# A change to a kernel

A Trainium2 kernel in raw Bass. Each change is traced through the code before it is run; then its result is given, and at the end why.

## The inputs

From the reference program:

~~~python
D_MODEL = 1024
BATCH = 1
SEQ = 256
DEPTH = 1
MEM_LEN = 256
NSA_HEAD_DIM = 64
NSA_WIDTH = D_MODEL // 2
NSA_HEADS = NSA_WIDTH // NSA_HEAD_DIM
NSA_KV_GROUPS = 2
NSA_Q_PER_KV = NSA_HEADS // NSA_KV_GROUPS
CMP_BLOCK = 32
CMP_STRIDE = 16
CMP_HIDDEN = 2 * NSA_HEAD_DIM
SLC_BLOCK = 64
SLC_TOPN = 16
SLC_QBLOCK = 64
WIN = 512
WIN_QBLOCK = 128
FORCE_SCORE = 1e4
HG_DK = 128
HG_DV = HG_DK
HG_HEADS = (D_MODEL - NSA_WIDTH) // HG_DK
HG_CHUNK = 64
XA_HEADS = 4
XA_HEAD_DIM = D_MODEL // XA_HEADS
PEER_HEADS = 8
PEER_NKEYS = 128
PEER_N_EXPERTS = PEER_NKEYS * PEER_NKEYS
PEER_DKEY = 128
PEER_TOPK = 16
PEER_TOKEN_BLOCK = 128
IN_SPLITS = (NSA_WIDTH,) + (NSA_KV_GROUPS * NSA_HEAD_DIM,) * 6 + (NSA_HEADS * 3,) + (HG_HEADS * HG_DK, HG_HEADS * HG_DK, HG_HEADS * HG_DV, HG_HEADS * HG_DV)
IN_COLS = sum(IN_SPLITS)
LN_EPS = 1e-5
NEG_INF = -1e30
DEEPNORM_ALPHA = (2.0 * DEPTH) ** 0.25
DEEPNORM_BETA = (8.0 * DEPTH) ** -0.25
_drawn_inputs = setup_inputs
def setup_inputs(seed: int = 0) -> dict:
    key = jax.random.key(seed)
    ks = jax.random.split(key, 18)
    def nrm(k, shape, scale):
        return jax.random.normal(k, shape, jnp.float32) * scale
    D = D_MODEL
    return {
        'x': nrm(ks[0], (BATCH, SEQ, D), 1.0),
        'mem': nrm(ks[1], (BATCH, MEM_LEN, D), 1.0),
        'w_in': nrm(ks[2], (DEPTH, D, IN_COLS), D ** -0.5),
        'cmp_pos': nrm(ks[3], (DEPTH, 2, CMP_BLOCK, NSA_HEAD_DIM), 0.1),
        'cmp_w1': nrm(ks[4], (DEPTH, 2, CMP_BLOCK * NSA_HEAD_DIM, CMP_HIDDEN), (CMP_BLOCK * NSA_HEAD_DIM) ** -0.5),
        'cmp_w2': nrm(ks[5], (DEPTH, 2, CMP_HIDDEN, NSA_HEAD_DIM), CMP_HIDDEN ** -0.5),
        'hgrn_lb_logits': nrm(ks[6], (DEPTH + 1, HG_HEADS, HG_DK), 0.5),
        'hgrn_norm_w': 1.0 + nrm(ks[7], (DEPTH, HG_HEADS, HG_DV), 0.02),
        'w_out': nrm(ks[8], (DEPTH, D, D), D ** -0.5 * DEEPNORM_BETA),
        'xa_wq': nrm(ks[9], (DEPTH, D, D), D ** -0.5),
        'xa_wkv': nrm(ks[10], (DEPTH, D, 2 * D), D ** -0.5),
        'xa_wo': nrm(ks[11], (DEPTH, D, D), D ** -0.5 * DEEPNORM_BETA),
        'peer_wq': nrm(ks[12], (DEPTH, D, PEER_HEADS * PEER_DKEY), D ** -0.5),
        'peer_subkeys': nrm(ks[13], (DEPTH, PEER_HEADS, 2, PEER_NKEYS, PEER_DKEY // 2), (PEER_DKEY // 2) ** -0.5),
        'peer_down': nrm(ks[14], (DEPTH, PEER_N_EXPERTS, D), D ** -0.5),
        'peer_up': nrm(ks[15], (DEPTH, PEER_N_EXPERTS, D), DEEPNORM_BETA),
        'ln_g': 1.0 + nrm(ks[16], (DEPTH, 3, D), 0.02),
        'ln_b': nrm(ks[17], (DEPTH, 3, D), 0.02),
    }
def setup_inputs(seed=0):
    import zlib
    import numpy as np
    out = dict(_drawn_inputs(seed))
    spreads = {}
    factors = {'hgrn_norm_w': 3.239}
    for name, (base, spread) in spreads.items():
        noise = np.random.default_rng([zlib.crc32(name.encode()), seed]).standard_normal(out[name].shape)
        drawn = base * np.exp(spread * noise) if base else spread * noise
        out[name] = jnp.asarray(drawn.astype(out[name].dtype))
    for name, factor in factors.items():
        out[name] = (out[name] * factor).astype(out[name].dtype)
    return out
~~~

## The kernel

This version passes the check below. Parts that the changes do not touch are left out, as marked.

~~~python
import numpy as np
import concourse.bass as bass
import concourse.mybir as mybir
FP32 = mybir.dt.float32
F32R = mybir.dt.float32r
BF16 = mybir.dt.bfloat16
F16 = mybir.dt.float16
U32 = mybir.dt.uint32
U16 = mybir.dt.uint16
ACT = mybir.ActivationFunctionType
ALU = mybir.AluOpType
AX = mybir.AxisListType
P = 128
D = 1024
S = 256
NT = S // P
KD = D // P
HD = 64
NH = 8
G = 2
REP = NH // G
CB, CS = 32, 16
NC = (S - CB) // CS + 1
HH = 4
XH = 4
PH = 8
TOPK = 16
NK = 128
E_TILES = NK * NK // P
ALPHA = 2.0 ** 0.25
EPS = 1e-5
VG = 2 * P + 3 * NH
RUNS = [("kc", "T", 0, 1), ("vc", "T", 0, 1), ("ks", "T", 0, 1), ("kw", "T", 0, 1), ("q", "T", 0, 4),
# ... lines 34 to 36 left out
OUTPUT_TILES = {"wo": [(0, 0), (0, 2), (1, 0), (0, 4), (0, 6), (1, 2), (1, 4), (1, 6)],
                "xo": [(0, 0), (1, 0), (0, 2), (0, 4), (0, 6), (1, 2), (1, 4), (1, 6)]}
JOINT, CROSS_JOINT = 3, 6
def plan():
    tiles, at, use = [], {}, 0
# ... lines 42 to 54 left out
                k = 0
                while k < KD:
                    m = min(per, KD - k)
                    tiles.append((name, kind, i, k, m, cols, k == 0, k + m == KD, use))
                    k += m
                use += NT
    return tiles, at, use
TILES, AT, USES = plan()
N1 = len(TILES)
DEPTH = 4
EARLY = 8
FIRST, WARM = 2, 28
LAST = 4
RING = 5
GATE_SCALE = 2.0 ** 15
HALF = E_TILES // 2
TOK = 8
GROUPS = S // TOK
VECTOR_READS = ("wo", "xo")
def consumers():
    count, out = 0, []
    for name, kind, i, k0, m, cols, first, last, use in TILES:
        if first:
            if name in VECTOR_READS:
                for t in range(NT):
                    out.append((1, 2 * i + t + 1 if name == "wo" else 4 + i + 2 * t + 1))
                continue
            for _ in range(1 if kind == "T" else NT):
                count += 1
                out.append((0, count))
    return out
TAKEN = consumers()
def banks():
    where = []
    for name, kind, i, k0, m, cols, first, last, use in TILES:
        if first:
            for t in range(1 if kind == "T" else NT):
                home = {("wo", 0): 2, ("wo", 1): 4, ("xo", 1): 4}.get((name, i))
                where.append((use + t) % 2 if home is None else home + t)
    before = [max((v for v in range(u) if where[v] == where[u]), default=None) for u in range(len(where))]
    return where, before
BANK, BEFORE = banks()
FIRST_HALVES = [n for n, (name, *_, last, use) in enumerate(TILES) if name in VECTOR_READS and last]
UNITS = []
for pair in range(REP // 2):
    UNITS += [(b, pair, t) for b in range(2) for t in range(NT)] + [(2, pair, 0)]
XU = len(UNITS)
# ... lines 102 to 104 left out
    def gemm(k):
        nonlocal n
        for _ in range(k):
            out.append(("gemm", n))
            if AT["hf"] <= n < AT["hf"] + HH:
                out.append(("decay", n - AT["hf"]))
            n += 1
    def bare(k):
        nonlocal n
        for _ in range(k):
            out.append(("bare", n))
            if AT["hf"] <= n < AT["hf"] + HH:
                out.append(("decay", n - AT["hf"]))
            n += 1
# ... lines 119 to 125 left out
    last = XU - 1
# ... lines 127 to 163 left out
    late = range(n, n + 4)
# ... lines 165 to 171 left out
        first = n
# ... lines 173 to 196 left out
    gemm(1)
    out += [("route", 3), ("route", 4)]
    gemm(1)
    out += [("route", h) for h in range(5, PH)]
    return out
ORDER = order()
DOWN, UP = N1, N1 + E_TILES
ALL = N1 + 2 * E_TILES
POOL_FROM, POOL_TO = N1 - 4, N1 + 24
DECODE = 8
WIDE = range(48, 121)
def slot(n):
    return n % EARLY if n < N1 else (n - N1 + N1 % EARLY) % RING
def slots():
    held, count, before, arrived = {}, [0] * EARLY, [], []
    for n in range(ALL):
        q = slot(n)
        before.append(held.get(q))
        held[q] = n
        count[q] += 16 if n >= FIRST else 0
        arrived.append(count[q])
    return before, arrived
SLOT_BEFORE, ARRIVED = slots()
def hi_slot(n):
    q = (n - AT["xo"]) % (2 * DEPTH)
    if AT["xo"] <= n < N1 and q >= DEPTH:
        return q
    return n % DEPTH
def hi_slots():
    held, before = {q: AT["xo"] - 1 for q in range(DEPTH, 2 * DEPTH)}, []
    for n in range(ALL):
        before.append(held.get(hi_slot(n)))
        held[hi_slot(n)] = n
    return before
HI_BEFORE = hi_slots()
def table_order():
    out = []
    g = 0
    for j in range(E_TILES):
        out.append(("down", j))
        if j == 30:
            out.append(("softmax", 0))
        if j >= 22 and j % 2 == 0 and (j - 22) // 2 < DECODE:
            out.append(("decode", (j - 22) // 2))
        if j == 44:
            out.append(("index", 0))
        if 0 < g <= GROUPS and out[-2] == ("gates", g - 1):
            out.append(("apply", g - 1))
        if g < GROUPS and j >= HALF + g * 15 // 8:
            out.append(("gates", g))
            g += 1
        if j == E_TILES - 3:
            out += [("act", 0), ("act", 1)]
    out += [("act", 2), ("act", 3)]
    for j in range(E_TILES):
        out.append(("up", j) if j < E_TILES - LAST else ("last", j))
        while g < 2 * GROUPS and j >= (g - GROUPS) * 39 // 20:
            out.append(("gates", g))
            g += 1
        if j + 4 < E_TILES:
            out.append(("act", j + 4))
    assert g == 2 * GROUPS
    return out
TABLE_ORDER = table_order()
class Steps:
    def __init__(self, engine, semaphore):
        self.engine, self.semaphore, self.count = engine, semaphore, 0
    def __call__(self, instruction):
        instruction.then_inc(self.semaphore, 1)
        self.count += 1
        return self.count
    def wait(self, count=None):
        self.engine.wait_ge(self.semaphore, self.count if count is None else count)
def build(nc, a):
    from contextlib import ExitStack
    ctx = ExitStack()
    with ctx:
        base = -(-nc.sbuf_base // 32) * 32
        place = {"at": base}
        def sb(name, shape, dt=FP32, at=None):
            size = int(np.prod(shape[1:])) * {FP32: 4, F32R: 4, BF16: 2, F16: 2, U32: 4}[dt]
            size = -(-size // 32) * 32
            where = place["at"] if at is None else at
            if at is None:
                place["at"] += size
            return nc.alloc_sbuf_tensor_at(name, shape, dt, offset=where)
        def ps(name, shape, dt=FP32):
            return ctx.enter_context(nc.psum_tensor(name, shape, dt))
        def sem(name):
            return ctx.enter_context(nc.semaphore(name))
# ... lines 287 to 292 left out
        hi = [sb(f"hi{i}", [P, D], F32R) for i in range(DEPTH)]
        raw, lo = [], []
        def raw_slot(i):
            at = place["at"]
            raw.append(sb(f"raw{i}", [P, D]))
            lo.append(sb(f"lo{i}", [P, D], F32R, at=at))
        for i in range(RING):
            raw_slot(i)
        R_at = place["at"]
        H = sb("H", [P, E_TILES, S])
# ... lines 303 to 327 left out
        route_at = place["at"]
        place["at"] += 288
        iota = sb("iota", [P, NK, 2], F16)
        one2 = [sb(f"one2_{i}", [P, TOK // 2, NK, 2], F16) for i in range(2)]
        same1 = sb("same1", [P, TOK // 2, HALF, 2], F16)
        one1_hi = [sb(f"one1_hi{i}", [P, TOK // 2, HALF, 2], F16) for i in range(2)]
        one1_lo = [sb(f"one1_lo{i}", [P, TOK // 2, HALF, 2], F16) for i in range(2)]
        act_at = place["at"]
        place["at"] += 1024
        assert place["at"] <= nc.sbuf_usable_end, place["at"] - nc.sbuf_usable_end
        ln_last = sb("ln_last", [P, 2, D], at=B_at)
        act_hi_at = (late_at, late_at + 2048, B_at + 8192, B_at + 9216)
        act_lo_at = (late_at + 1024, act_at, B_at + 10240, B_at + 11264)
        a_hi = [sb(f"act_hi{i}", [P, S], F32R, at=act_hi_at[i]) for i in range(4)]
        a_lo = [sb(f"act_lo{i}", [P, S], F32R, at=act_lo_at[i]) for i in range(4)]
        place["at"] = R_at
        for i in range(RING, EARLY):
            raw_slot(i)
        o_at = place["at"]
        o_hi = sb("o_hi", [P, KD, S], F32R)
        o_lo = sb("o_lo", [P, KD, S], F32R)
        hi += [sb(f"hi{DEPTH + i}", [P, D], F32R, at=o_at + i * D * 4) for i in range(DEPTH)]
        ln_gb = sb("ln_gb", [P, 2, D])
        xk_at = place["at"]
        xk = sb("xk", [P, KD, S])
        xT = sb("xT", [P, KD, S], at=xk_at)
        xq_at = place["at"]
        xq = sb("xq", [P, KD, S])
        memT = sb("memT", [P, KD, S], at=xq_at)
        xv_at = place["at"]
        xv = sb("xv", [P, NT, D])
        hg_t = sb("hg_t", [P, NT, 512], at=xv_at)
        qT = sb("qT", [P, REP, S])
        kT = [sb(f"kT{i}", [P, S]) for i in range(2)]
# ... lines 362 to 397 left out
        QF = sb("QF", [P, HH, S])
        KB = sb("KB", [P, HH, S])
# ... lines 400 to 465 left out
        act_hi, act_lo = sem("act_hi"), sem("act_lo")
# ... lines 467 to 469 left out
        def unit(u):
            b, pair, t = UNITS[u]
            return b, pair, t, REP if b < 2 else G * NT * 2, P * (t + 1) if b < 2 else NC
        TURNED = (1, 2, 4, 6, 8, 10)
        def turned_out(i, b):
            return psG[i][:] if i < 2 else turned_bank(i)[:, b * 512:(b + 1) * 512]
        def turned_bank(i):
            return psT if i in (2, 5) else psO
        def pair_of(p):
            return (p_hi[:], p_lo[:]) if p == 0 else (o_hi[:, 2:4, :], o_lo[:, 2:4, :])
        def later_half(columns, L):
            return columns.rearrange("p (n b l) -> p n b l", b=2, l=L)[:, :, 1, :]
        def cross_half(h):
            return slice(h % 2 * 512, h % 2 * 512 + 512)
        @block.sync
        def _(sp):
            for i in range(4):
                part = slice(2 * i, 2 * i + 2)
                sp.dma_start(xT[:, part, :], a["xT"][:, part, :]).then_inc(x_in[i], 16)
                if i % 2 == 0:
                    half = slice(i * D // 4, (i + 2) * D // 4)
                    sp.dma_start(raw[0][:, half], a["w_stream"][0][:, half]).then_inc(first_in[i // 2], 16)
            for n in range(1, FIRST):
                for c in range(2):
                    half = slice(c * D // 2, (c + 1) * D // 2)
                    sp.dma_start(raw[n][:, half], a["w_stream"][n][:, half]).then_inc(first_in[2 * n + c], 16)
            for n in range(FIRST, ALL):
                if SLOT_BEFORE[n] is not None:
                    sp.wait_ge(tile_used, SLOT_BEFORE[n] + 1)
                src = a["w_stream"][n] if n < DOWN else a["down"][n - DOWN] if n < UP else a["up"][n - UP]
                sp.dma_start(raw[slot(n)][:], src).then_inc(raw_in[slot(n)], 16)
                if EARLY <= n < EARLY + 4:
                    kv, part = (n - EARLY) // 2, slice((n - EARLY) % 2 * CB // 4, ((n - EARLY) % 2 + 1) * CB // 4)
                    sp.dma_start(w1[:, kv, part, :], a["w1"][:, kv, part, :]).then_inc(w1_in, 16)
                if n == 16:
                    sp.dma_start(memT[:], a["memT"]).then_inc(mem_in, 16)
            for t in range(NT):
                for c, ready in ((0, half_ready), (1, norm_ready)):
                    cols = slice(c * 512, (c + 1) * 512)
                    sp.wait_ge(ready, 2 * NT + t + 1)
                    sp.dma_start(a["out"][t * P:(t + 1) * P, cols], x2[:, t, cols]).then_inc(out_done, 16)
            sp.wait_ge(out_done, 16 * 2 * NT)
        @block.gpsimd
        def _(pool):
            pool.memset(att[:], 0.0).then_inc(att_zero, 1)
            pool.wait_ge(hi_done, FIRST)
            for dst, name in ((ident, "ident"), (identb, "identb"), (causal, "causal"),
                              (cmp_mask, "cmp_mask"), (cmp_any, "cmp_any")):
                pool.dma_start(dst[:], a[name]).then_inc(const_in, 16)
            pool.dma_start(lb[:, 0:2, :], a["lb"]).then_inc(rec_in, 16)
            for dst, name in ((pos, "pos"), (w2, "w2")):
                pool.dma_start(dst[:], a[name]).then_inc(comp_in, 16)
            pool.wait_ge(act_took, 2)
            for g in range(G):
                for par in range(2):
                    pool.dma_start(kcp[par * HD:(par + 1) * HD, :, g, 0:S - par],
                                   kvc[g * HD:(g + 1) * HD, :, par:S]).then_inc(shift_in, 16)
            pool.dma_start(norm_w[:], a["norm_w"].broadcast_to([P, 512])).then_inc(norm_in, 16)
            pool.wait_ge(hidden_done, 1)
            pool.dma_start(level_mask[:], a["level_mask"]).then_inc(mask_in, 16)
            pool.dma_start(x_tok[:], a["x_tok"]).then_inc(xtok_in, 16)
            for i, name in enumerate(("ln_g", "ln_b")):
                pool.dma_start(ln_gb[:, i, :], a[name][0:1, :].broadcast_to([P, D])).then_inc(ln_in, 16)
            pool.wait_ge(norm_ready, NT)
            for i, name in enumerate(("ln_g", "ln_b")):
                pool.dma_start(ln_gb[:, i, :], a[name][1:2, :].broadcast_to([P, D])).then_inc(ln_in, 16)
            pool.dma_start(subk[:], a["subk"]).then_inc(subk_in, 16)
            for dst, name in ((iota16, "iota16"), (iota, "iota")):
                pool.dma_start(dst[:], a[name]).then_inc(subk_in, 16)
            pool.wait_ge(turn_lo, TURNED[5])
            for n in range(POOL_FROM, POOL_TO):
                pool.wait_ge(hi_done, n + 1)
                pool.tensor_tensor(lo[slot(n)][:], raw[slot(n)][:], hi[hi_slot(n)][:].bitcast(FP32), ALU.subtract)\
                    .then_inc(lo_pool, 1)
            pool.wait_ge(h_out, E_TILES)
            for i, name in enumerate(("ln_g", "ln_b")):
                pool.dma_start(ln_last[:, i, :], a[name][2:3, :].broadcast_to([P, D])).then_inc(ln_in, 16)
        @block.scalar
        def _(act):
            def split(n):
                act.wait_ge(raw_in[slot(n)], ARRIVED[n])
                if HI_BEFORE[n] is not None:
                    act.wait_ge(tile_used, HI_BEFORE[n] + 1)
                act.activation(hi[hi_slot(n)][:], raw[slot(n)][:], ACT.Copy).then_inc(hi_done, 1)
            def take(n):
                name, kind, i, k0, m, cols, first, last, use = TILES[n]
                if not last or name in VECTOR_READS:
                    return
                act.wait_ge(tile_used, n + 1)
                if kind == "T":
                    src = psG[use % 2][:, 0:S]
                    if name == "hf":
                        act.activation(Fa[:, i * S:(i + 1) * S], src, ACT.Tanh, scale=0.5).then_inc(act_took, 1)
                        return
                    dst = {"kc": kvc[:, 0, :], "vc": kvc[:, 1, :], "ks": kT[0][:], "kw": kT[1][:],
                           "q": qT[:, i % REP, :], "hq": hq[:, i % HH, :], "mk": xk[:, i, :], "xq": xq[:, i, :],
                           "pq": qryT[:, i, :]}[name]
                    act.activation(dst, src, ACT.Copy).then_inc(act_took, 1)
                    return
                for t in range(NT):
# ... lines 570 to 575 left out
                    elif name == "hv":
                        act.activation(hv[:, t, :], src, ACT.Copy).then_inc(act_took, 1)
                    elif name == "hg":
                        act.activation(hg[:, t, :], src, ACT.Copy)
                        act.activation(hg_t[:, t, :], src, ACT.Tanh, scale=0.5).then_inc(act_took, 1)
                    else:
                        act.activation(xv[:, t, i * 512:(i + 1) * 512], src, ACT.Copy).then_inc(act_took, 1)
            def exp_unit(u):
                b, g, t, heads, keys = unit(u)
# ... lines 585 to 591 left out
                for r in range(heads):
                    last = act.activation(probs[:, r * S:r * S + keys], psS[:, r * S:r * S + keys], ACT.Exp,
                                          bias=neg_max[:, u % 2, r:r + 1], scale=HD ** -0.5,
                                          accum_out=row_sum[:, u % 2, r:r + 1])
                last.then_inc(exp_done, 1)
            def take_probsT(u):
                b, g, t, heads, keys = unit(u)
                act.wait_ge(turned, u + 1)
                if u:
                    act.wait_ge(pv_done, u)
                if b == 2:
                    act.activation(probsT[0:NC, 0:heads * P], psT[0:NC, 0:heads * P], ACT.Copy).then_inc(probsT_ready, 1)
                else:
                    w = heads * P * (keys // P)
                    act.activation(probsT[:, 0:w], psT[:, 0:w], ACT.Copy).then_inc(probsT_ready, 1)
            def cross_exps(h):
                act.wait_ge(cross_max, h + 1)
                if h >= 2:
                    act.wait_ge(cross_turned, h - 1)
                else:
                    act.wait_ge(turned, XU)
                for t in range(NT):
                    at = h % 2 * 512 + t * S
                    last = act.activation(probs[:, at:at + S], psS[:, at:at + S], ACT.Exp,
                                          bias=neg_max[:, h % 2, t:t + 1], scale=(D // XH) ** -0.5,
                                          accum_out=row_sum[:, h % 2, t:t + 1])
                last.then_inc(cross_exp, 1)
            def cross_take(h):
                act.wait_ge(cross_turned, h + 1)
                if h >= 2:
                    act.wait_ge(cross_valued, h - 1)
                else:
                    act.wait_ge(pv_done, XU)
                act.activation(probsT[:, cross_half(h)], psT[:, 0:512], ACT.Copy).then_inc(cross_probsT, 1)
            for i in range(4):
                part = slice(2 * i, 2 * i + 2)
                act.wait_ge(x_in[i], 16)
                act.activation(o_hi[:, part, :], xT[:, part, :], ACT.Copy).then_inc(split_hi, 1)
                if i % 2 == 0:
                    half = slice(i * D // 4, (i + 2) * D // 4)
# ... lines 632 to 634 left out
            for n in range(1, FIRST):
                for c in range(2):
                    half = slice(c * D // 2, (c + 1) * D // 2)
                    act.wait_ge(first_in[2 * n + c], 16)
                    act.activation(hi[n][:, half], raw[n][:, half], ACT.Copy).then_inc((first_hi, hi_done)[c], 1)
            for n in range(FIRST, DEPTH):
                split(n)
            for what, i in ORDER:
                if what in ("gemm", "bare"):
                    take(i)
                    split(i + DEPTH)
                    if i == AT["hv"]:
                        act.wait_ge(mem_in, 16)
                        act.activation(b_hi, memT[:], ACT.Copy).then_inc(split_hi, 1)
                elif what == "blocks":
                    act.wait_ge(lb_max, 1)
                    act.activation(lb[:, 2:4, :], lb[:, 2:4, :], ACT.Exp).then_inc(lb_exp, 1)
                elif what == "hidden":
                    act.wait_ge(hidden_done, 1)
                    act.activation(parts[:], psM[:, 0:P], ACT.Copy).then_inc(parts_ready, 1)
                elif what == "gelu":
                    act.wait_ge(hidden_done, 2)
                    act.activation(hx[:], psM[:, P:P + 2 * G * NC], ACT.Copy).then_inc(hidden_out, 1)
                    act.wait_ge(hidden_out, 2)
                    act.activation(hy[:], hy[:], ACT.Tanh, scale=(2 / np.pi) ** 0.5).then_inc(tanh_done, 1)
                elif what == "compressed":
                    act.wait_ge(cmp_done, 1)
                    act.activation(kcmp[:], psM[:, 192:192 + NC], ACT.Copy)
                    act.activation(vcmp[:], psM[0:NC, 256:256 + P], ACT.Copy).then_inc(cmp_out, 1)
                elif what == "scores":
                    exp_unit(i)
# ... lines 666 to 690 left out
                elif what == "cross_values":
                    act.wait_ge(cross_valued, i + 1)
                    act.activation(b_hi[:, 2 * i:2 * i + 2, :], psO[:, cross_half(i)].rearrange("p (k c) -> p k c", c=S),
                                   ACT.Copy).then_inc(cross_hi, 1)
                elif what == "level" and i[0] == 8:
                    act.wait_ge(level_done, 17)
                    act.activation(att_off[:], psM, ACT.Copy).then_inc(off_ready, 1)
                elif what == "read_out":
                    act.wait_ge(read_done, i + 1)
                    act.activation(oh[:, i, :], psO[:, i * 512:(i + 1) * 512], ACT.Copy).then_inc(read_out_ready, 1)
                elif what == "route":
                    for u in range(i * NT, (i + 1) * NT):
# ... lines 703 to 713 left out
                elif what == "turn":
                    t = i % 2
                    dst = o_hi if i < 4 else b_hi
                    for b in range(2) if i >= 2 else (1,):
                        act.wait_ge(turn_done, TURNED[i] + (b - 1 if i >= 2 else 0))
                        act.activation(dst[:, 4 * b:4 * b + 4, t * P:(t + 1) * P],
                                       turned_out(i, b).rearrange("p (k c) -> p k c", c=P), ACT.Copy).then_inc(turn_hi, 1)
            act.wait_ge(const_in, 16 * 5)
            act.activation(warm[:], ident[:, 0:8], ACT.Gelu)
            for what, j in TABLE_ORDER:
                if what == "down":
                    act.wait_ge(tile_used, DOWN + j + 1)
                    if j in WIDE:
                        act.activation(H[:, j, :], psG[j % 2][:, S:2 * S], ACT.Copy).then_inc(h_low, 1)
                    if j - 1 in WIDE:
                        act.wait_ge(h_sum, WIDE.index(j - 1) + 1)
# ... lines 730 to 735 left out
                    act.activation(chosen_s[:], chosen_s[:], ACT.Exp).then_inc(gate_exp, 1)
                elif what == "index":
                    act.wait_ge(index_done, 3)
                    act.activation(g_hi[:], psO[:, 2 * S:3 * S], ACT.Copy, scale=GATE_SCALE).then_inc(index_out, 1)
                    for q in range(3):
                        act.activation((i1T, i2T, gT)[q][:], psO[:, q * S:(q + 1) * S], ACT.Copy,
                                       scale=(1.0, 1.0, GATE_SCALE)[q]).then_inc(index_out, 1)
                elif what == "act":
                    if j == 0:
                        act.wait_ge(gated, GROUPS)
                    if j == HALF:
                        act.wait_ge(gated, 2 * GROUPS)
                    if j >= 4:
                        act.wait_ge(tile_used, UP + j - 3)
                    act.activation(a_hi[j % 4][:], H[:, j, :], ACT.Copy).then_inc(act_hi, 1)
                elif what == "up" and j + DEPTH < E_TILES:
                    split(UP + j + DEPTH)
            for t in range(NT):
                act.wait_ge(var_ready, 3 + 2 * NT + t)
                act.activation(std2[:, t, 0:1], mv2[:, t, 1:2], ACT.Sqrt).then_inc(std_ready, 1)
        @block.vector
        def _(dve):
            step = Steps(dve, dve_step)
            def rest(n):
                if POOL_FROM <= n < POOL_TO or n >= ALL:
                    return
                dve.wait_ge(hi_done, n + 1)
                dve.tensor_tensor(lo[slot(n)][:], raw[slot(n)][:], hi[hi_slot(n)][:].bitcast(FP32), ALU.subtract)\
                    .then_inc(lo_done, 1)
            def add_residual(n, tokens=range(NT)):
                name, kind, i, k0, m, cols, first, last, use = TILES[n]
                if not last:
                    return
# ... lines 769 to 782 left out
            def variance(t, st, m, eps=EPS):
                dve.bn_aggr(m[:, t, :], st[:, t, :, :].rearrange("p c s -> p (c s)")).then_inc(dve_step, 1)
                step.count += 1
                step.wait()
                dve.tensor_scalar(m[:, t, 1:2], m[:, t, 1:2], eps, None, ALU.add).then_inc(var_ready, 1)
            def normalize(w, t, z, m, sd, rs, gb):
                dve.wait_ge(ln_in, 32 * (w + 1))
                for half, ready in ((slice(0, D // 2), half_ready), (slice(D // 2, D), norm_ready)):
                    step(dve.scalar_tensor_tensor(out=z[:, half], in0=z[:, half], scalar=m[:, t, 0:1], in1=gb[:, 0, half],
                                                  op0=ALU.subtract, op1=ALU.mult))
                    if ready is half_ready:
                        dve.wait_ge(std_ready, 3 + w * NT + t)
                        step(dve.reciprocal(rs[:, t, 0:1], sd[:, t, 0:1]))
                    step.wait()
                    dve.scalar_tensor_tensor(out=z[:, half], in0=z[:, half], scalar=rs[:, t, 0:1], in1=gb[:, 1, half],
                                             op0=ALU.mult, op1=ALU.add).then_inc(ready, 1)
            def max_unit(u):
                b, g, t, heads, keys = unit(u)
                dve.wait_ge(s_done, u + 1)
                if b == 2:
# ... lines 803 to 811 left out
                    dve.tensor_tensor(cmp_s[:], cmp_s[:], row_max[:].unsqueeze(2).broadcast_to([P, heads, NC]),
                                      ALU.subtract).then_inc(max_done, 1)
                    return
                step(dve.tensor_reduce(row_max[:, 0:heads],
# ... lines 816 to 819 left out
            def cross_maxima(h):
                dve.wait_ge(cross_scored, h + 1)
                step(dve.tensor_reduce(row_max[:, 0:NT], psS[:, cross_half(h)].rearrange("p (t n) -> p t n", n=S),
                                       AX.X, ALU.max))
                step.wait()
                dve.tensor_scalar(neg_max[:, h % 2, 0:NT], row_max[:, 0:NT], -(D // XH) ** -0.5, None, ALU.mult)\
                    .then_inc(cross_max, 1)
            def cross_weigh(h):
                dve.wait_ge(cross_exp, h + 1)
                step(dve.reciprocal(coef[:, 0:NT], row_sum[:, h % 2, 0:NT]))
                step.wait()
                both = probs[:, cross_half(h)].rearrange("p (t n) -> p t n", n=S)
                dve.tensor_tensor(both, both, coef[:, 0:NT].unsqueeze(2).broadcast_to([P, NT, S]), ALU.mult)\
                    .then_inc(cross_weighed, 1)
# ... lines 834 to 858 left out
            def gather(p):
                dve.wait_ge(pair_hi, p + 1)
                high, low = pair_of(p)
                dve.tensor_tensor(low, psO[:, 0:512].rearrange("p (j n) -> p j n", n=S), high.bitcast(FP32), ALU.subtract)\
                    .then_inc(pair_lo, 1)
            def lower_bound():
# ... lines 865 to 867 left out
                dve.tensor_tensor(lb[:, 2:4, :], lb[:, 0:2, :], lb[:, 4, :].unsqueeze(1).broadcast_to([P, 2, HH]),
                                  ALU.subtract).then_inc(lb_max, 1)
                dve.wait_ge(lb_exp, 1)
                step(dve.tensor_tensor(lb[:, 4, :], lb[:, 2, :], lb[:, 3, :], ALU.add))
# ... lines 872 to 899 left out
            LOWEST = -3.0e38
# ... lines 901 to 938 left out
            for what, i in ORDER:
# ... lines 940 to 946 left out
                elif what == "blocks":
# ... lines 948 to 955 left out
                    for kv in range(2):
                        for g in range(G):
# ... lines 958 to 960 left out
                            last = dve.tensor_tensor(blk[:, kv, :, g * NC:(g + 1) * NC], src,
                                                     pos[:, kv, :].unsqueeze(2).broadcast_to([P, CB // 2, NC]),
                                                     ALU.add)
                    last.then_inc(blocks_ready, 1)
                elif what == "gelu":
                    dve.wait_ge(hidden_out, 1)
# ... lines 967 to 1004 left out
                elif what == "cross_values":
                    dve.wait_ge(cross_hi, i + 1)
                    dve.tensor_tensor(b_lo[:, 2 * i:2 * i + 2, :], psO[:, cross_half(i)].rearrange("p (k c) -> p k c", c=S),
                                      b_hi[:, 2 * i:2 * i + 2, :].bitcast(FP32), ALU.subtract).then_inc(cross_lo, 1)
                elif what == "decay":
                    dve.wait_ge(act_took, TAKEN[TILES[AT["hf"] + i][8]][1])
# ... lines 1011 to 1016 left out
                elif what == "level" and i[0] < 8:
# ... lines 1018 to 1031 left out
                    else:
                        L = 1 << (j - 1)
# ... lines 1034 to 1039 left out
                    if t == 1 and j >= 1:
                        L = 1 << (j - 1)
# ... lines 1042 to 1093 left out
            dve.tensor_tensor(chosen_s[:], chosen_s[:], gate_z[:].unsqueeze(2).broadcast_to([P, PH * NT, TOPK]),
                              ALU.subtract).then_inc(shifted, 1)
            step(dve.tensor_copy(ranked_f[:].rearrange("p u c a b -> p (u c a) b"),
                                 ranked_i[:].rearrange("p u c a -> p (u c a)").unsqueeze(2)
# ... lines 1098 to 1100 left out
            def decode(i):
                c, first = i // 4, i // 2 % 2 * PH
                units = slice(first, first + PH)
                rows = PH * TOPK // 2
                e = picked_e[:, c, units].rearrange("p u k a -> p (u k) a")
                if i % 2 == 0:
                    step(dve.tensor_tensor(e.rearrange("p n (a b) -> p n a b", b=2),
                                           iota16[:].unsqueeze(1).broadcast_to([P, rows, TOPK, 2]),
                                           picked_f[:, c, first * TOPK:(first + PH) * TOPK]
                                           .rearrange("p (n b) -> p n b", b=2).unsqueeze(2)
                                           .broadcast_to([P, rows, TOPK, 2]), ALU.is_equal))
                    step.wait()
                    step(dve.tensor_tensor(picked_e[:, c, units], picked_e[:, c, units],
                                           ranked_f[:, units, c].rearrange("p u a b -> p u (a b)").unsqueeze(2)
                                           .broadcast_to([P, PH, TOPK // 2, 2 * TOPK]), ALU.mult))
                    return
                for half in (16, 8, 4):
                    step.wait()
                    step(dve.tensor_tensor(e[:, :, 0:half], e[:, :, 0:half], e[:, :, half:2 * half], ALU.add))
                step.wait()
                step(dve.tensor_tensor(chosen[:, c, units, :].rearrange("p u k -> p (u k)")
                                       .rearrange("p (n b) -> p n b", b=2), e[:, :, 0:2], e[:, :, 2:4], ALU.add))
            def gate_weights():
                dve.wait_ge(gate_exp, 1)
                step(dve.tensor_reduce(gate_z[:], chosen_s[:], AX.X, ALU.add))
                step.wait()
                step(dve.reciprocal(gate_z[:], gate_z[:]))
                step.wait()
                dve.tensor_tensor(chosen_s[:], chosen_s[:], gate_z[:].unsqueeze(2).broadcast_to([P, PH * NT, TOPK]),
                                  ALU.mult).then_inc(gate_ready, 1)
# ... lines 1131 to 1136 left out
                def pairs(x, n):
                    return x[:, t0:t0 + TOK].rearrange("p (k b) -> p k b", b=2).unsqueeze(2)\
                        .broadcast_to([P, TOK // 2, n, 2])
                def columns(c0, n):
                    return iota[:, c0:c0 + n, :].unsqueeze(1).broadcast_to([P, TOK // 2, n, 2])
# ... lines 1142 to 1146 left out
            def apply_gates(g):
                half, t0, s = g // GROUPS, g % GROUPS * TOK, g % 2
                if g % GROUPS == 0:
                    dve.wait_ge(h_out, (half + 1) * HALF)
                dve.wait_ge(gates_done, g + 1)
                h = H[:, half * HALF:(half + 1) * HALF, t0:t0 + TOK]
                dve.tensor_tensor(h, psO[:, s * 512:(s + 1) * 512].rearrange("p (k j) -> p j k", k=TOK), h, ALU.mult)\
                    .then_inc(gated, 1)
            def add_low(j):
                dve.wait_ge(h_low, WIDE.index(j) + 1)
                dve.tensor_tensor(H[:, j, :], psG[j % 2][:, 0:S], H[:, j, :], ALU.add).then_inc(h_sum, 1)
            for what, j in TABLE_ORDER:
                if what == "down":
                    if j - 1 in WIDE:
                        add_low(j - 1)
                    rest(DOWN + j + 3)
                elif what in ("up", "last"):
                    rest(UP + j + 3)
                elif what == "decode":
                    decode(j)
                    if j == DECODE - 1:
                        gate_weights()
                elif what == "index":
                    dve.wait_ge(index_out, 4)
                    step(dve.tensor_tensor(g_lo[:], gT[:], g_hi[:], ALU.subtract))
                    step.wait()
                    one_hot(0)
                elif what == "gates":
                    if j + 1 < 2 * GROUPS:
                        one_hot(j + 1)
                    if j >= GROUPS:
                        apply_gates(j)
                elif what == "apply":
                    apply_gates(j)
                elif what == "act":
                    dve.wait_ge(act_hi, j + 1)
                    dve.tensor_tensor(a_lo[j % 4][:], H[:, j, :], a_hi[j % 4][:].bitcast(FP32), ALU.subtract)\
                        .then_inc(act_lo, 1)
            for t in range(NT):
                if t == 0:
                    dve.wait_ge(first_half, len(FIRST_HALVES) + 1)
                for c in range(2):
                    if t == 1:
                        dve.wait_ge((third_quarter, tile_used)[c], (1, N1 + 2 * E_TILES - LAST + 1)[c])
                    z = x2[:, t, c * 512:(c + 1) * 512]
                    step(dve.scalar_tensor_tensor(out=z, in0=z, scalar=ALPHA * GATE_SCALE,
                                                  in1=(psS, psT)[t][:, c * 512:(c + 1) * 512],
                                                  op0=ALU.mult, op1=ALU.add))
                    step.wait()
# ... lines 1196 to 1200 left out
        def _(pe):
            def three(out, hi_l, lo_l, hi_r, lo_r, start, stop):
                pe.matmul(out, hi_l, hi_r, start=start, stop=False)
                pe.matmul(out, hi_l, lo_r, start=False, stop=False)
                return pe.matmul(out, lo_l, hi_r, start=False, stop=stop)
            def lo_wait(n):
                if POOL_FROM <= n < POOL_TO:
                    pe.wait_ge(lo_pool, n - POOL_FROM + 1)
                else:
                    pe.wait_ge(lo_done, n + 1 if n < POOL_FROM else n + 1 - (POOL_TO - POOL_FROM))
# ... lines 1211 to 1347 left out
            def cross_scores(h):
                pe.wait_ge(act_took, TAKEN[TILES[AT["xq"] + 2 * h + 1][8]][1])
                if h >= 2:
                    pe.wait_ge(cross_exp, h - 1)
                else:
                    pe.wait_ge(turn_lo, TURNED[3])
                for t in range(NT):
                    at = h % 2 * 512 + t * S
                    for kk in range(2):
                        mm = pe.matmul(psS[:, at:at + S], xq[:, 2 * h + kk, t * P:(t + 1) * P],
                                       xk[:, 2 * h + kk, :], start=kk == 0, stop=kk == 1)
                mm.then_inc(cross_scored, 1)
            def cross_probs(h):
                pe.wait_ge(cross_weighed, h + 1)
                if h:
                    pe.wait_ge(cross_probsT, h)
                for t in range(NT):
                    for kb in range(2):
                        mm = pe.transpose(psT[:, (t * 2 + kb) * P:(t * 2 + kb + 1) * P],
                                          probs[:, h % 2 * 512 + t * S + kb * P:h % 2 * 512 + t * S + (kb + 1) * P],
                                          ident[:])
                mm.then_inc(cross_turned, 1)
            def cross_values(h):
                pe.wait_ge(cross_probsT, h + 1)
                if h >= 2:
                    pe.wait_ge(cross_lo, h - 1)
                turned_probs = probsT[:, cross_half(h)].rearrange("p (t k n) -> p t k n", t=NT, k=2)
                for d in range(2):
                    at = h % 2 * 512 + d * S
                    for kb in range(2):
                        mm = pe.matmul(psO[:, at:at + S].rearrange("p (t n) -> p t n", t=NT),
                                       xv[:, kb, (2 * h + d) * P:(2 * h + d + 1) * P], turned_probs[:, :, kb, :],
                                       start=kb == 0, stop=kb == 1)
                mm.then_inc(cross_valued, 1)
# ... lines 1382 to 1384 left out
            for what, i in ORDER:
# ... lines 1386 to 1434 left out
                elif what == "level":
# ... lines 1436 to 1443 left out
                    for h in range(HH):
# ... lines 1445 to 1453 left out
                        else:
                            L = 1 << (j - 1)
# ... lines 1456 to 1527 left out
            def gates(g):
                s = g % 2
                pe.wait_ge(one_ready, g + 1)
                if g == 0:
                    pe.wait_ge(index_out, 4)
                if g >= 2:
                    pe.wait_ge(gated, g - 1)
                out = psO[:, s * 512:(s + 1) * 512].rearrange("p (k j) -> p k j", k=TOK)
                for k in range(TOK):
                    pe.matmul(out[:, k, :], one2[s][:, k // 2, :, k % 2], one1_hi[s][:, k // 2, :, k % 2], start=True, stop=False)
                    mm = pe.matmul(out[:, k, :], one2[s][:, k // 2, :, k % 2], one1_lo[s][:, k // 2, :, k % 2], start=False, stop=True)
                mm.then_inc(gates_done, 1)
            def last(j0):
                for t in range(NT):
                    cut = slice(t * P, (t + 1) * P)
                    for columns in ((0, 1),) if t == 0 else ((0,), (1,)):
                        for j in range(j0, E_TILES):
                            n = UP + j
                            s = hi_slot(n)
                            lo_wait(n)
                            pe.wait_ge(act_lo, j + 1)
                            stop = j == E_TILES - 1
                            for left, right, sp in ((a_hi[j % 4], hi[s], False), (a_hi[j % 4], lo[slot(n)], False),
                                                    (a_lo[j % 4], hi[s], stop)):
                                for c in columns:
                                    mm = pe.matmul((psS, psT)[t][:, c * 512:(c + 1) * 512], left[:, cut],
                                                   right[:, c * 512:(c + 1) * 512], start=False, stop=sp)
                        mm.then_inc(first_half if t == 0 else third_quarter if columns == (0,) else tile_used, 1)
            def up(j):
                n = UP + j
                lo_wait(n)
                pe.wait_ge(act_lo, j + 1)
                s = hi_slot(n)
                for t in range(NT):
                    cut = slice(t * P, (t + 1) * P)
                    for left, right, st in ((a_hi[j % 4], hi[s], j == 0), (a_hi[j % 4], lo[slot(n)], False),
                                            (a_lo[j % 4], hi[s], False)):
                        for c in range(2):
                            mm = pe.matmul((psS, psT)[t][:, c * 512:(c + 1) * 512], left[:, cut],
# ... lines 1567 to 1586 left out
def tile_of(w):
    return w.reshape(KD, P, P).transpose(1, 0, 2).reshape(P, D)
# ... lines 1589 to 1597 left out
    for n, (name, kind, i, k0, m, cols, first, last, use) in enumerate(TILES):
# ... lines 1599 to 1621 left out
def kernel(x, mem, w_in, cmp_pos, cmp_w1, cmp_w2, hgrn_lb_logits, hgrn_norm_w, w_out,
# ... lines 1623 to 1649 left out
    aps = {k: nc.dram_tensor(f"in_{k}", v.shape, mybir.dt.from_np(v.dtype), kind="ExternalInput").ap()
           for k, v in arrays.items()}
    aps["out"] = nc.dram_tensor("out_x", (S, D), FP32, kind="ExternalOutput").ap()
# ... lines 1653 to 1656 left out
~~~

## The check

Each version is built for the chip and then run in the instruction-level simulator with its race detector on. The run must end, and the outputs must be finite and agree with the reference within bounds. A version can fail by a data race, a semaphore race, a deadlock, NaN or inf, wrong values, a read of memory that it has not written, or a refusal by the build. The simulator fills memory that was never written with NaN and refuses most reads of bytes that still belong to an earlier tile.

## Change 1, to the kernel above

~~~diff
--- before.py
+++ after.py
@@ -64,7 +64,7 @@
 DEPTH = 4
 EARLY = 8
 FIRST, WARM = 2, 28
-LAST = 4
+LAST = 8
 RING = 5
 GATE_SCALE = 2.0 ** 15
 HALF = E_TILES // 2
@@ -206,7 +206,13 @@
 DECODE = 8
 WIDE = range(48, 121)
 def slot(n):
-    return n % EARLY if n < N1 else (n - N1 + N1 % EARLY) % RING
+    if n < N1:
+        return n % EARLY
+    if UP + E_TILES - LAST <= n < UP + E_TILES - LAST + EARLY - RING:
+        return RING + n - (UP + E_TILES - LAST)
+    return (n - N1 + N1 % EARLY - (EARLY - RING if n >= UP + E_TILES - LAST else 0)) % RING
+def act_slot(j):
+    return j % 4 + (4 if j >= E_TILES - 4 else 0)
 def slots():
     held, count, before, arrived = {}, [0] * EARLY, [], []
     for n in range(ALL):
@@ -221,6 +227,8 @@
     q = (n - AT["xo"]) % (2 * DEPTH)
     if AT["xo"] <= n < N1 and q >= DEPTH:
         return q
+    if UP + E_TILES - LAST <= n < UP + E_TILES - 4:
+        return 2 * DEPTH + n % DEPTH
     return n % DEPTH
 def hi_slots():
     held, before = {q: AT["xo"] - 1 for q in range(DEPTH, 2 * DEPTH)}, []
@@ -258,6 +266,9 @@
     assert g == 2 * GROUPS
     return out
 TABLE_ORDER = table_order()
+def late_tiles(j):
+    first = E_TILES - LAST + 2 * (j + DEPTH - (E_TILES - LAST))
+    return range(max(first, E_TILES - LAST), min(first + 2, E_TILES - 1))
 class Steps:
     def __init__(self, engine, semaphore):
         self.engine, self.semaphore, self.count = engine, semaphore, 0
@@ -340,13 +351,19 @@
         act_lo_at = (late_at + 1024, act_at, B_at + 10240, B_at + 11264)
         a_hi = [sb(f"act_hi{i}", [P, S], F32R, at=act_hi_at[i]) for i in range(4)]
         a_lo = [sb(f"act_lo{i}", [P, S], F32R, at=act_lo_at[i]) for i in range(4)]
+        place["at"] = R_at + (EARLY - RING) * 4096
+        hi_last = [sb(f"hi_last{i}", [P, D], F32R) for i in range(DEPTH)]
+        for i in range(4, 8):
+            a_hi.append(sb(f"act_hi{i}", [P, S], F32R))
+            a_lo.append(sb(f"act_lo{i}", [P, S], F32R))
+        H_REUSED = (place["at"] - R_at) // (S * 4)
         place["at"] = R_at
         for i in range(RING, EARLY):
             raw_slot(i)
         o_at = place["at"]
         o_hi = sb("o_hi", [P, KD, S], F32R)
         o_lo = sb("o_lo", [P, KD, S], F32R)
-        hi += [sb(f"hi{DEPTH + i}", [P, D], F32R, at=o_at + i * D * 4) for i in range(DEPTH)]
+        hi += [sb(f"hi{DEPTH + i}", [P, D], F32R, at=o_at + i * D * 4) for i in range(DEPTH)] + hi_last
         ln_gb = sb("ln_gb", [P, 2, D])
         xk_at = place["at"]
         xk = sb("xk", [P, KD, S])
@@ -496,6 +513,8 @@
             for n in range(FIRST, ALL):
                 if SLOT_BEFORE[n] is not None:
                     sp.wait_ge(tile_used, SLOT_BEFORE[n] + 1)
+                if n == UP + E_TILES - LAST:
+                    sp.wait_ge(act_lo, EARLY - RING << 2)
                 src = a["w_stream"][n] if n < DOWN else a["down"][n - DOWN] if n < UP else a["up"][n - UP]
                 sp.dma_start(raw[slot(n)][:], src).then_inc(raw_in[slot(n)], 16)
                 if EARLY <= n < EARLY + 4:
@@ -548,6 +567,8 @@
         def _(act):
             def split(n):
                 act.wait_ge(raw_in[slot(n)], ARRIVED[n])
+                if n == UP + E_TILES - LAST:
+                    act.wait_ge(act_lo, H_REUSED)
                 if HI_BEFORE[n] is not None:
                     act.wait_ge(tile_used, HI_BEFORE[n] + 1)
                 act.activation(hi[hi_slot(n)][:], raw[slot(n)][:], ACT.Copy).then_inc(hi_done, 1)
@@ -745,11 +766,16 @@
                         act.wait_ge(gated, GROUPS)
                     if j == HALF:
                         act.wait_ge(gated, 2 * GROUPS)
-                    if j >= 4:
+                    if 4 <= j < E_TILES - 4:
                         act.wait_ge(tile_used, UP + j - 3)
-                    act.activation(a_hi[j % 4][:], H[:, j, :], ACT.Copy).then_inc(act_hi, 1)
-                elif what == "up" and j + DEPTH < E_TILES:
+                    act.activation(a_hi[act_slot(j)][:], H[:, j, :], ACT.Copy).then_inc(act_hi, 1)
+                elif what == "up" and j + DEPTH < E_TILES - LAST:
                     split(UP + j + DEPTH)
+                elif what == "up":
+                    for late in late_tiles(j):
+                        split(UP + late)
+                elif what == "last" and j == E_TILES - LAST:
+                    split(UP + E_TILES - 1)
             for t in range(NT):
                 act.wait_ge(var_ready, 3 + 2 * NT + t)
                 act.activation(std2[:, t, 0:1], mv2[:, t, 1:2], ACT.Sqrt).then_inc(std_ready, 1)
@@ -1160,8 +1186,13 @@
                     if j - 1 in WIDE:
                         add_low(j - 1)
                     rest(DOWN + j + 3)
-                elif what in ("up", "last"):
+                elif what == "up" and j + 3 < E_TILES - LAST:
                     rest(UP + j + 3)
+                elif what == "up":
+                    for late in late_tiles(j):
+                        rest(UP + late)
+                elif what == "last" and j == E_TILES - LAST:
+                    rest(UP + E_TILES - 1)
                 elif what == "decode":
                     decode(j)
                     if j == DECODE - 1:
@@ -1180,7 +1211,7 @@
                     apply_gates(j)
                 elif what == "act":
                     dve.wait_ge(act_hi, j + 1)
-                    dve.tensor_tensor(a_lo[j % 4][:], H[:, j, :], a_hi[j % 4][:].bitcast(FP32), ALU.subtract)\
+                    dve.tensor_tensor(a_lo[act_slot(j)][:], H[:, j, :], a_hi[act_slot(j)][:].bitcast(FP32), ALU.subtract)\
                         .then_inc(act_lo, 1)
             for t in range(NT):
                 if t == 0:
@@ -1543,12 +1574,12 @@
                     for columns in ((0, 1),) if t == 0 else ((0,), (1,)):
                         for j in range(j0, E_TILES):
                             n = UP + j
-                            s = hi_slot(n)
+                            s, q = hi_slot(n), act_slot(j)
                             lo_wait(n)
                             pe.wait_ge(act_lo, j + 1)
                             stop = j == E_TILES - 1
-                            for left, right, sp in ((a_hi[j % 4], hi[s], False), (a_hi[j % 4], lo[slot(n)], False),
-                                                    (a_lo[j % 4], hi[s], stop)):
+                            for left, right, sp in ((a_hi[q], hi[s], False), (a_hi[q], lo[slot(n)], False),
+                                                    (a_lo[q], hi[s], stop)):
                                 for c in columns:
                                     mm = pe.matmul((psS, psT)[t][:, c * 512:(c + 1) * 512], left[:, cut],
                                                    right[:, c * 512:(c + 1) * 512], start=False, stop=sp)
~~~

### Trace

1. The diff, in order.
- `LAST` goes from 4 to 8. It touches `TABLE_ORDER` and the final `tile_used` count.
- `slot`: UP+120..UP+122 go to raw slots 5, 6, 7; later tiles continue the ring of 5. `act_slot` is new.
- `hi_slot`: UP+120..UP+123 go to `hi[8..11]`.
- `late_tiles(j)` is a new helper giving pairs of late tiles.
- SBUF: `hi_last`, `a_hi[4..7]`, `a_lo[4..7]` are laid over H; `H_REUSED` and the longer `hi` list follow.
- sync: an `act_lo` wait before the DMA of UP+120.
- scalar `split`: an `act_lo` wait at UP+120.
- scalar table loop: activation slots, a narrower `tile_used` wait, a new split schedule.
- vector table loop: a new `rest` schedule and `a_lo[act_slot(j)]`.
- tensor `last`: `q = act_slot(j)` replaces `j % 4`.

2. Constants: E_TILES = 128, so the `up` entries run j = 0..119 and the `last` entries j = 120..127. `act j+4` follows each entry while j+4 < 128, so act 124 follows last 120 and act 127 follows last 123.

3. Raw slots. Let c = N1 % 8. UP+119 uses (247+c) % 5 and UP+123 uses (251+c-3) % 5 = (248+c) % 5. The ring continues without a gap. SLOT_BEFORE of UP+123 is UP+115, and of UP+127 is UP+119. The sync queue waits on `tile_used` for those, and `up` supplies them. Slots 5..7 were last held by tiles below N1. Their counts in `ARRIVED` carry on per slot, so raw arrivals are counted properly.

4. Do raw slots 5..7 overwrite live H? They take 3 × 4096 = 12288 bytes from R_at, which is H tiles 0..11 at 1024 bytes each. The wait is `EARLY - RING << 2`; subtraction binds first, giving 12. `act_lo` reaches 12 when vector has read H[11], after scalar read it (`dve.wait_ge(act_hi, j + 1)`). The gate multiply of the upper half touches H[64..127] only. No live tile is overwritten.

5. Layout of the new buffers. `place["at"]` starts at R_at + 12288; four `hi_last` take 16384, reaching 28672; eight activation buffers take 8192, reaching 36864. H_REUSED = 36864 / 1024 = 36. All this is inside H's 131072 bytes, so no space is added. The first write into it is `split(UP+120)`, behind `act.wait_ge(act_lo, H_REUSED)`, and every later scalar write follows on the same queue. Vector writes `a_lo[4]` only after `act_hi` 125, which scalar raises later than that wait. Ordered.

6. hi slots. `hi` has 4 + 4 + 4 = 12 entries, so indices 8..11 are valid. UP+120..123 have no predecessor there. UP+124..127 use n % 4, whose earlier holders are UP+116..119. The split of UP+127 waits for the use of UP+119, available after `up(119)`.

7. Scalar's split schedule. For j ≤ 115, `j + DEPTH < 120` holds and up j splits UP+j+4, ending with UP+119. For j = 116, `late_tiles` gives first = 120 + 2·(116+4-120) = 120, so 120 and 121. j = 117 gives 122, 123; j = 118 gives 124, 125; j = 119 gives first = 126 and end min(128, 127), so 126. last 120 splits UP+127. Every tile is split once and in order, so `hi_done` counts remain absolute.

8. Does vector's `rest` schedule cover the same set? Its first branch is `elif what == "up" and j + 3 < E_TILES - LAST`, that is j < 117. Before the up phase, `rest(DOWN + j + 3)` at j = 127 covered UP+2. Up 0 does UP+3, up 115 does UP+118, up 116 does UP+119. At j = 116 the test is 119 < 120, true, so the second branch is not taken.

9. Up 117 is the first to reach `for late in late_tiles(j)`. Its value is 120 + 2·(117-116) = 122, so it rests UP+122 and UP+123. Up 118 rests 124 and 125, up 119 rests 126, and last 120 rests 127. UP+120 and UP+121 belong to `late_tiles(116)`, which vector never evaluates. `max(first, 120)` does not bring them back, since first is 122. The scalar threshold (j+4) agrees with the helper; vector's (j+3) does not.

10. Could Pool handle the two? Its range is `POOL_FROM, POOL_TO = N1 - 4, N1 + 24`, far below UP+120 = N1+248. The printed increment of `lo_done` for these tiles is in `rest`, and the table loop is printed whole. Nothing else makes up for the two.

11. Effect on tensor. `lo_wait(n)` past Pool asks `lo_done >= n + 1 - 28`. Through UP+119 the count agrees. Late increments number six, for 122, 123, 124, 125, 126, 127. The wait for UP+120 is met by rest(UP+122), for UP+121 by rest(UP+123), and so on, with UP+125 met by rest(UP+127). UP+126 needs a seventh increment and UP+127 an eighth. Neither exists.

12. Before that point, does something fail sooner? At j = 120, tensor reads `lo[5]`, which still holds the raw weight of UP+120, and likewise `lo[6]` for UP+121. Those bytes are finite and written by DMA. Their arrival is ordered through `raw_in`, scalar's split, `hi_done` and vector's later rest. The partial sums would be wrong but finite, and no output is compared before the run ends. For 122..125 the count met belongs to a tile two further on, so each low part is ready. Only vector increments `lo_done`, in queue order, so no different increment can meet a wait.

13. Does vector avoid blocking before step 11? rest(UP+127) waits for `hi_done` of UP+127, from scalar's split after `up(119)` is used and the DMA arrives. That DMA also waits only on `up(119)`. Acts 124..127 have no `tile_used` wait, and `a_hi[4..7]` are distinct from 0..3 still being read. So all six increments arrive.

14. Where tensor stops. The call of `last` is in left-out lines; the printed table starts its entries at 120. In the t = 0 pass, at j = 126, tensor waits on `lo_done` for ever. `first_half` never receives its increment from `last`, so vector remains at `dve.wait_ge(first_half, len(FIRST_HALVES) + 1)`. Scalar then lacks `var_ready` and sync lacks the final `half_ready`. All four stand still.

15. Weighing. Reuse of H, hi, raw and activation slots traces cleanly. The missing rests of UP+120 and UP+121 are certain on every schedule. The stale low parts are used first but show only in finished outputs, while the shortage of two increments stops the run before any output is stored. The forecast is a hang in the final accumulation.

Verdict before the run: it deadlocks (chance of passing: 3 in 100).

### Result

The version read memory that it had not written, or went out of bounds.

~~~text
RuntimeError: Attempt to read data for sbuf tensor lo5_119 (id: 76) accessed memory that's potentially conflicting with
  - raw5_118 (line 293, 
~~~

## Trying a fix

Step 9 found it: vector skips `late_tiles(116)`. UP+120 uses slot 5, so tensor's read of `lo5_119` meets bytes owned by `raw5_118`, allocated at line 293; the message is cut there. Step 12's allowance fails, hence no hang. Vector's schedule must add UP+120 and UP+121.

~~~diff
--- before.py
+++ after.py
@@ -1187,7 +1187,7 @@
                         add_low(j - 1)
                     rest(DOWN + j + 3)
-                elif what == "up" and j + 3 < E_TILES - LAST:
-                    rest(UP + j + 3)
                 elif what == "up":
+                    if j + 3 < E_TILES - LAST:
+                        rest(UP + j + 3)
                     for late in late_tiles(j):
                         rest(UP + late)
~~~

At j = 116 vector now rests UP+119, then UP+120 and UP+121; below 116 `late_tiles` is empty. All eight late increments arrive in order, so `lo_done` reaches the counts tensor awaits. The new waits need scalar's splits in the `up 116` entry, whose DMAs depend only on earlier tiles, so no cycle appears. The reused H space stays guarded. The remaining risk is the left-out call of `last` and the left-out placements. Chance of passing: 90 in 100.

The patched version passed the check.

The run confirms that the refused read is gone and the outputs agree; the patched version was not run on a chip. The patch cures the fault and gives up no part of the change. By the code, resting the pair at the start of trip 117 would also serve (not run). The forecast's "depend only on earlier tiles" leaves out two waits: UP+120's DMA also waits for `act_lo` to reach 12, through `EARLY - RING << 2`, and its split waits for `act_lo` to reach `H_REUSED`, which is 36. Vector raises both counts in `act` entries that come before `up 116` in `TABLE_ORDER`, so there is still no cycle.

## Why change 1 failed

The deciding rule is the stated one of the check: most reads of bytes that still belong to an earlier tile are refused, and this matmul's read of `lo[5]` was, finite or not. Before the change, `elif what in ("up", "last")` ran `rest(UP + j + 3)` on every trip, so each low tile was written before its read. By the code a chip would be harmed too: raw weights serve as low parts, and two waits stay unmet (not run).

The trace in hindsight. Steps 8 to 10 hold; step 12 misjudged the first effect. It called the bytes in `lo[5]` "finite and written by DMA", and so harmless until outputs are compared. It assumed that a write under the name `raw5` makes a read under `lo5` acceptable.

The printed `lo.append(sb(f"lo{i}", [P, D], F32R, at=at))` shows two tensors on one address, and the check refuses most reads of bytes still owned by another. Putting the two together gives the refusal at j = 120, before the stall at j = 126 that steps 14 and 15 took for the first failure. Step 15 repeated the error in "show only in finished outputs".

The hang of steps 11 and 14 follows from the code but was not reached. The patched version does not have it, since all eight late tiles are rested.

To carry over. When a loop's prefetch distance changes to a batched helper, list the tiles each engine handles at the switch-over trip. Where a tile is skipped and its buffer shares an address under two names, look for the first read under the unwritten name before looking for the starved wait.
